# A change to a kernel

A Trainium2 kernel in raw Bass. Each change is traced through the code before it is run; then its result is given, and at the end why.

## The inputs

From the reference program:

~~~python
D_MODEL = 1024
BATCH = 1
SEQ = 256
DEPTH = 2
CTX_LEN = 256
GRID_W = 64
W_A = D_MODEL // 4
A_GROUPS = 4
A_CHUNK = 128
W_B = D_MODEL // 4
CONV_W = 3
HEAD_DIM = 64
W_C = D_MODEL // 2
N_HEADS = W_C // HEAD_DIM
N_KV = 2
WINDOW = 128
BLOCK = 128
MIX_WIDTH = W_A + W_B + W_C
ROPE_BASE = 10000.0
QUARTER = HEAD_DIM // 4
ATTN_SCALE = HEAD_DIM ** -0.5
EPS = 1e-6
SPLITS = (W_A, 2 * W_A, 2 * W_A + W_B, 2 * W_A + 2 * W_B, 2 * W_A + 3 * W_B,
          2 * W_A + 3 * W_B + W_C, 2 * W_A + 3 * W_B + W_C + N_KV * HEAD_DIM)
KV_START = 2 * W_A + 3 * W_B + W_C
IN_COLS = KV_START + 2 * N_KV * HEAD_DIM
N_EXPERTS = 16
N_GROUPS = 4
EXPERTS_PER_GROUP = N_EXPERTS // N_GROUPS
TOP_K = 2
D_EXPERT = 512
kernel_name = "hybrid_parallel_mixer_diffusion_trunk"
_drawn_inputs = setup_inputs
def setup_inputs(seed: int = 0) -> dict:
    key = jax.random.key(seed)
    ks = jax.random.split(key, 24)
    f32 = jnp.float32
    def nrm(k, shape, s):
        return jax.random.normal(k, shape, f32) * s
    return {
        "x": nrm(ks[0], (BATCH, SEQ, D_MODEL), 1.0),
        "c": nrm(ks[1], (BATCH, D_MODEL), 1.0),
        "ctx": nrm(ks[2], (BATCH, CTX_LEN, D_MODEL), 1.0),
        "c_ctx": nrm(ks[3], (D_MODEL,), 1.0),
        "w_mod": nrm(ks[4], (DEPTH, D_MODEL, 6 * D_MODEL), 0.5 * D_MODEL ** -0.5),
        "b_mod": nrm(ks[5], (DEPTH, 6 * D_MODEL), 0.02),
        "norm1_g": 1.0 + nrm(ks[6], (DEPTH, D_MODEL), 0.02),
        "norm2_g": 1.0 + nrm(ks[7], (DEPTH, D_MODEL), 0.02),
        "w_in": nrm(ks[8], (DEPTH, D_MODEL, IN_COLS), D_MODEL ** -0.5),
        "gmlp_g": 1.0 + nrm(ks[9], (DEPTH, W_A), 0.02),
        "w_s": nrm(ks[10], (DEPTH, A_GROUPS, A_CHUNK, A_CHUNK), A_CHUNK ** -0.5),
        "b_s": nrm(ks[11], (DEPTH, A_GROUPS, A_CHUNK), 0.02),
        "conv_w": nrm(ks[12], (DEPTH, CONV_W, W_B), CONV_W ** -0.5),
        "attn_sink": nrm(ks[13], (DEPTH, N_HEADS), 0.5),
        "w_out": nrm(ks[14], (DEPTH, MIX_WIDTH, D_MODEL), MIX_WIDTH ** -0.5),
        "router_w": nrm(ks[15], (D_MODEL, N_EXPERTS), D_MODEL ** -0.5),
        "router_b": nrm(ks[16], (N_EXPERTS,), 0.01),
        "w_gate": nrm(ks[17], (DEPTH, N_EXPERTS, D_MODEL, D_EXPERT), D_MODEL ** -0.5),
        "w_up": nrm(ks[18], (DEPTH, N_EXPERTS, D_MODEL, D_EXPERT), D_MODEL ** -0.5),
        "w_down": nrm(ks[19], (DEPTH, N_EXPERTS, D_EXPERT, D_MODEL), D_EXPERT ** -0.5),
        "final_g": 1.0 + nrm(ks[20], (D_MODEL,), 0.02),
    }
def setup_inputs(seed=0):
    import zlib
    import numpy as np
    out = dict(_drawn_inputs(seed))
    spreads = {}
    factors = {'gmlp_g': 6.049, 'b_s': 8.0, 'attn_sink': 21.756, 'final_g': 8.779}
    for name, (base, spread) in spreads.items():
        noise = np.random.default_rng([zlib.crc32(name.encode()), seed]).standard_normal(out[name].shape)
        drawn = base * np.exp(spread * noise) if base else spread * noise
        out[name] = __import__('jax').numpy.asarray(drawn.astype(out[name].dtype))
    for name, factor in factors.items():
        out[name] = (out[name] * factor).astype(out[name].dtype)
    return out
~~~

## The kernel

This version passes the check below. Parts that the changes do not touch are left out, as marked.

~~~python
from contextlib import ExitStack
import numpy as np
import concourse.bass as bass
from concourse import mybir
F32 = mybir.dt.float32
I32 = mybir.dt.int32
U32 = mybir.dt.uint32
ALU = mybir.AluOpType
ACT = mybir.ActivationFunctionType
AX = mybir.AxisListType.X
P = 128
MB = 1 << 20
# ... lines 13 to 23 stand in the diff
    tok = np.arange(2 * P, dtype=np.float32)
    inv = (ROPE_BASE ** (-np.arange(quarter, dtype=np.float32) / quarter)).astype(np.float32)
    ang = np.stack([np.floor(tok / GRID_W)[:, None] * inv, (tok % GRID_W)[:, None] * inv], axis=1)
    cos, sin = np.cos(ang), np.sin(ang)
    cos2 = np.stack([cos, cos], axis=2).reshape(2, P, head_dim)
    sin2 = np.stack([-sin, sin], axis=2).reshape(2, P, head_dim)
    i, j = np.arange(P)[:, None], np.arange(P)[None, :]
# ... lines 31 to 37 stand in the diff
    i, j = np.arange(P)[:, None], np.arange(P)[None, :]
    before = (np.arange(n_experts)[None, :] < np.arange(n_experts + 1)[:, None]).reshape(1, -1)
    return np.concatenate([i < j, np.ones((P, P)), np.tile(before, (P, 1))], axis=1).astype(np.float32)
class Stage:
    def __init__(self, sem, total):
        self.sem, self.total = sem, total
    def at(self, layer, n):
        return layer * self.total + n
# ... lines 46 to 54 left out
class Tally:
    def __init__(self, eng, sem):
        self.eng, self.sem, self.n = eng, sem, 0
# ... lines 58 to 61 left out
    def link(self, ins):
        self.eng.wait_ge(self.sem, self.inc(ins))
def hybrid_trunk(nc, x, c, ctx, c_ctx, w_mod, b_mod, norm1_g, norm2_g, w_in, gmlp_g, w_s, b_s,
                 conv_w, attn_sink, w_out, router_w, router_b, w_gate, w_up, w_down, final_g,
                 consts, rconsts, out):
    DEPTH, D, _ = w_mod.shape
    KD = D // P
    W_A = gmlp_g.shape[1]
    A_GROUPS = w_s.shape[1]
    NH = attn_sink.shape[1]
    HD = 64
    NKV = 2
    W_C = NH * HD
# ... lines 75 to 81 left out
    NE = w_gate.shape[1]
    FE = w_gate.shape[3]
# ... lines 84 to 94 stand in the diff
        def sb(name, shape, dt=F32):
            return es.enter_context(nc.sbuf_tensor(name, shape, dt))
        def sem(name):
            return es.enter_context(nc.semaphore(name))
        def lsem(name):
            return [sem(f"{name}_{l}") for l in range(DEPTH)]
        mod_d = nc.dram_tensor("mod_rows", [DEPTH, 2, MODW], F32).ap()
        hsort = nc.dram_tensor("h_by_expert", [NTILE * SLOTS, D], F32).ap()
        ysort = nc.dram_tensor("y_by_expert", [NTILE * SLOTS, D], F32).ap()
# ... lines 104 to 108 left out
        qkbuf = sb("qk_tokens", [P, NALL * (W_C + 256) + NALL * P])
        qtbuf = sb("q_k_transposed", [P, 4096])
        cst = sb("consts_sb", [P, N_CONST])
        mrow = sb("modulation_sums", [P, MH])
# ... lines 113 to 125 left out
        mx = sb("score_max", [P, NH])
        nmx = sb("minus_max", [P, 2, NH])
        rsum = sb("prob_sum", [P, 2, NH])
        esink = sb("sink_prob", [P, NH])
        rden = sb("inverse_sum", [P, NH])
# ... lines 131 to 137 stand in the diff
            return slot(n, 0, KD * FE).rearrange("p (k f) -> p k f", k=KD)
        def wup(n):
            return slot(n, KD * FE, KD * FE).rearrange("p (k f) -> p k f", k=KD)
        def wdown(n):
            return slot(n, 2 * KD * FE, KF * D).rearrange("p (k f) -> p k f", k=KF)
# ... lines 143 to 184 left out
        vv = qkbuf[:, NALL * QW:NALL * QW + NALL * P].rearrange("p (t n) -> p t n", t=NALL)
        vt = vbuf[:, :].rearrange("p (t n) -> p t n", t=NALL)
        yc = ybuf[:, :].rearrange("p (j t) -> p j t", j=2)
        rows = qtbuf[:, 0:P]
        ws_raw = qtbuf[:, P:P + 512].rearrange("p (h q) -> p h q", h=A_GROUPS)
# ... lines 190 to 203 stand in the diff
        s_rw = sem('s_router_weights')
        s_cvec = sem('s_cvec')
# ... lines 206 to 211 left out
        s_modw = [sem("s_modstored_even"), sem("s_modstored_odd")]
# ... lines 213 to 268 left out
        s_sig = Stage(sem("s_sigmoid"), 1)
        s_msk = Stage(sem("s_mask"), 1)
# ... lines 271 to 276 stand in the diff
        GATE, UP, DOWN = (0, 2), (1, 3), (4, 5)
# ... lines 278 to 291 stand in the diff
        s_yd = lsem('s_ystored')
        s_g2 = Stage(sem("s_g2"), 32)
# ... lines 294 to 302 left out
        s_yz = sem("s_ysort_rest")
        s_pl = sem("s_pool_chain")
        s_passed, s_pool_passed = sem("s_passed"), sem("s_pool_passed")
# ... lines 306 to 326 left out
        def n_stored(upto, parity):
            return sum(not turned(n) for n in range(parity, upto, 2))
# ... lines 329 to 348 left out
        def _(sp):
# ... lines 350 to 357 left out
            def load_win(l, g):
                c0, n = cols_of[g]
                window.room(n * 4 * D)
                window.started(n * 4 * D, s_win[g].sem, s_win[g].at(l, 16))
# ... lines 362 to 368 left out
            def load_small(l):
# ... lines 370 to 374 left out
                sp.dma_start(rows[0:MT_N1, :], b_mod[l, 0:2 * D].rearrange("(r p) -> r p", p=P)).then_inc(s_row.sem, 16)
                sp.dma_start(rows[MT_N1:MT_CONV, :], norm1_g[l].rearrange("(k p) -> k p", p=P)).then_inc(s_row.sem, 16)
                sp.dma_start(rows[MT_GMLP:N_ROWS, :], gmlp_g[l].rearrange("(j p) -> j p", p=P)).then_inc(s_row.sem, 16)
                sp.dma_start(rows[MT_CONV:MT_GMLP, :], conv_w[l].rearrange("w (j p) -> (w j) p", p=P)).then_inc(s_row.sem, 16)
            window = Window(sp, 4 * MB)
# ... lines 380 to 388 stand in the diff
                for i, (dst, src) in enumerate(expert_parts(l, e, n)):
                    if i not in parts:
                        continue
                    window.room(MB)
                    sp.dma_start(dst, src).then_inc(s_we[r][i], 16)
                    window.started(MB, s_we[r][i], weights_at(l, r, e // RING + 1))
            def load_expert_looped(l, e, n, use, first):
                r, q = n % RING, (n - 1) % RING
# ... lines 397 to 403 stand in the diff
                        sp.wait_ge(s_we[q][i + 3], before * 16 + weights_at(l, q, 0))
                    else:
                        sp.wait_ge(s_we[r][i - 3], use * 16 + weights_at(l, r, 0))
                    sp.dma_start(dst, src).then_inc(s_we[r][i], 16)
# ... lines 408 to 410 left out
            sp.dma_start(cst[:, :], consts).then_inc(s_const, 16)
# ... lines 412 to 432 left out
            for l in range(DEPTH):
# ... lines 434 to 444 left out
                for s in range(NT[l] // 2):
                    dst = cz(l).rearrange("p j t -> p (j t)") if s == 0 else ybuf[:, :]
# ... lines 447 to 464 left out
                sp.wait_ge(s_modw[1], 32 * n_stored(6 * l + 6, 1))
                for s in range(NT[l] // 2):
                    sp.dma_start(vbuf[:, :] if s == 0 else ybuf[:, :], mod_part(l, s, 5)).then_inc(s_g2.sem, 16)
                window.limit = 2 * MB
                load_expert(l, 2, l + 2, [i for i in range(4) if i not in early])
# ... lines 470 to 477 stand in the diff
                    for j in range(RING):
                        first = sp.value_load(tab[l][0:1, bass.ds(i * RING + (j + 1), 1)], min_val=0, max_val=NTILE)
                        load_expert_looped(l, i * RING + (RING + j), l + j, i + 2, first)
                first = sp.value_load(tab[l][0:1, NE - 3:NE - 2], min_val=0, max_val=NTILE)
                load_expert_looped(l, NE - 1, l + (NE - 1) % RING, (NE - 1) // RING + 1, first)
                if l + 1 < DEPTH:
                    window.flying = [(MB, s_we[(NE - 1 + l) % RING][i], weights_at(l, (NE - 1 + l) % RING, (NE - 1) // RING + 1))
                                     for i in range(3, 6)]
                    first = sp.value_load(tab[l][0:1, NE - 2:NE - 1], min_val=0, max_val=NTILE)
                    sp.wait_ge(s_d[l], first)
# ... lines 488 to 493 left out
                else:
                    sp.wait_ge(s_scat.sem, s_scat.at(l, 32 * NT[l]))
                    sp.dma_start(qtbuf[:, 0:D], final_g.partition_broadcast(P)).then_inc(s_fg, 16)
# ... lines 497 to 501 left out
        def _(pool):
            nc.gpsimd.memset(work(0, 9984, 256), 0.0).then_inc(s_sctz, 1)
            def store_mod(pieces):
                for n in pieces:
# ... lines 506 to 508 left out
                    for s in range(2):
                        a = 64 * (n % 2) + s
                        pool.dma_start(mod_d[n // 6, s, (n % 6) * D:(n % 6 + 1) * D].rearrange("(h n) -> h n", h=2),
                                       mrow[a:a + 64 - s:32, :], accum_op=ALU.add).then_inc(s_modw[n % 2], 16)
# ... lines 513 to 518 left out
            for l in range(DEPTH):
                if l == 0:
                    nc.gpsimd.memset(qtbuf[:, 2048:4096], 0.0).then_inc(s_kz.sem, 1)
                for t in range(NALL):
                    pool.wait_ge(s_ss.sem, s_ss.at(l, t + 1))
                    inv_root(st[:, 1, t:t + 1], st[:, 0, t:t + 1], D).then_inc(s_r1.sem, 1)
# ... lines 525 to 528 left out
                    pool.wait_ge(s_vs.sem, s_vs.at(l, t + 1))
                    inv_root(st[:, 5, t:t + 1], st[:, 4, t:t + 1], W_A).then_inc(s_rv.sem, 1)
# ... lines 531 to 572 stand in the diff
                        pool.indirect_dma_start(
                            out=ybuf2(t, k), out_offset=None, in_=ysort,
                            in_offset=bass.IndirectOffsetOnAxis(ap=posi[:, k, t:t + 1].bitcast(U32), axis=0)).then_inc(s_yg[t].sem, 16)
            for t in range(NX):
                pool.wait_ge(s_ssf, t + 1)
                inv_root(st[:, 1, t:t + 1], st[:, 0, t:t + 1], D).then_inc(s_rf, 1)
        @block.scalar
        def _(act):
            def copy_mod(piece):
# ... lines 582 to 584 left out
                if n_stored(piece, piece % 2) > 0:
                    act.wait_ge(s_modw[piece % 2], 32 * n_stored(piece, piece % 2))
                a = 64 * (piece % 2)
                nc.scalar.copy(mrow[a:a + 64, :], mod_bank(piece)[64 - a:128 - a, :]).then_inc(s_mh, 1)
            def columns1(l, t):
                act.wait_ge(s_ta.sem, s_ta.at(l, 2 * t + 1))
                bank, s = pb[4 + (2 * t) % 4], t // NX
                if l == 0:
                    ins = nc.scalar.copy(ht(l)[:, 0:HK, t * P:(t + 1) * P], bank[:, :].rearrange("p (k t) -> p k t", k=HK))
                else:
                    for k in range(HK):
                        ins = nc.scalar.activation(ht(l)[:, k, t * P:(t + 1) * P], bank[:, k * P:(k + 1) * P], ACT.Identity,
                                                   scale=a1t[:, s, k:k + 1], bias=sht[:, s, k:k + 1])
                ins.then_inc(s_tA.sem, 1)
            def copy_turned(piece):
                act.wait_ge(s_modt, n_turned(piece + 1))
                for s in range(2):
                    ins = nc.scalar.copy(modt[:, piece // 6, piece % 6, s, :].rearrange("p (h b) -> p h b", h=2),
# ... lines 603 to 610 left out
            for l in range(DEPTH):
# ... lines 612 to 628 left out
                if l == 0:
# ... lines 630 to 634 left out
                    for s in range(2):
                        for k in range(HK):
                            h = ht(l)[:, k, s * NX * P:(s + 1) * NX * P]
                            ins = nc.scalar.activation(h, h, ACT.Identity, scale=a1t[:, s, k:k + 1], bias=sht[:, s, k:k + 1])
                        ins.then_inc(s_hmA, 1)
                turning = None
                for n, (kind, i, eng) in enumerate(proj_jobs(l)):
# ... lines 642 to 651 left out
                    N = NT[l] * P
                    if kind == "q":
                        ins = nc.scalar.copy(qk[:, i, 0:W_C], bank[:, :])
                    elif kind == "v":
                        ins = nc.scalar.activation(vt[:, i, :], bank[:, 0:W_A], ACT.Gelu_apprx_tanh)
                    elif kind == "c":
                        ins = nc.scalar.copy(cz(l)[:, i, 0:N], bank[:, 0:N])
                    elif kind == "b":
                        ins = nc.scalar.copy(mixt(l)[:, 2 + i, 0:N], bank[:, 0:N])
                    else:
                        ins = nc.scalar.activation(mixt(l)[:, i, 0:N], bank[:, 0:N], ACT.Gelu_apprx_tanh)
# ... lines 663 to 701 left out
                def quarters(t):
# ... lines 703 to 705 left out
                    nc.scalar.copy(logit_quarters(l), pb[0][:, 0:P]).then_inc(s_lqc.sem, 1)
                act.wait_ge(s_rw, 32)
                def columns2(t):
# ... lines 709 to 711 left out
                    nc.scalar.copy(hr(l, t % 2)[:, 0:512], pb[4 + 2 * (t % 2)][:, :]).then_inc(s_h2A.sem, 1)
                for t in range(NT[l]):
                    act.wait_ge(s_ox.sem, s_ox.at(l, NT[l] + t + 1))
                    nc.scalar.activation(h2[:, t, :], xres[:, t, :], ACT.Square, accum_out=st[:, 2, t:t + 1]).then_inc(s_ss2.sem, 1)
# ... lines 716 to 720 left out
                nc.scalar.activation(esink[:, 0:1], rbb[:, 0:1], ACT.Sigmoid)
                columns2(NT[l] - 1)
# ... lines 723 to 743 stand in the diff
            for t in range(NX):
                act.wait_ge(s_comb.sem, s_comb.at(l, t + 1))
                nc.scalar.activation(hr(l, t), xres[:, t, :], ACT.Square, accum_out=st[:, 0, t:t + 1]).then_inc(s_ssf, 1)
        @block.tensor
        def _(pe):
            pe.wait_ge(s_const, 16)
            pe.wait_ge(s_cvec, 32)
            pe.transpose(pb[0][:, 0:16], work(0, 9216, 128)[0:16, :], ident[0:16, 0:16]).then_inc(s_ctp, 1)
            def modulate(m):
                piece, kh = m // 2, m % 2
                pe.wait_ge(s_wm[m % 4], 16 * (m // 4 + 1))
                if kh == 0 and piece >= 2:
                    pe.wait_ge(s_mr, piece if piece == NP - 1 else piece - 1)
# ... lines 757 to 770 left out
            for l in range(DEPTH):
# ... lines 772 to 808 left out
                for n, (kind, i, _) in enumerate(J):
# ... lines 810 to 823 left out
                            pe.wait_ge(s_pV.sem, s_pV.at(l, evacuated(J, n - 3, "V")))
                    N = cols_of[kind][1]
# ... lines 826 to 858 left out
                pe.wait_ge(s_pV.sem, s_pV.at(l, evacuated(J, len(J), "V")))
# ... lines 860 to 981 left out
                W = (NT[l] + 1) * NE
                pe.matmul(pb[1][:, 0:W], rc[:, R_BEFORE:R_BEFORE + P], chosen_experts(l)[:, 0:W], start=True, stop=False)
                for u in range(1, NT[l] + 1):
# ... lines 985 to 1051 stand in the diff
            link = dv.link
            V = nc.vector
            def rows1(l, t):
# ... lines 1055 to 1057 left out
                V.tensor_scalar(hr(l, t % 2), xres[:, t, :], st[:, 1, t:t + 1], None, ALU.mult).then_inc(s_hr.sem, 1)
            def add_mod(piece):
                dve.wait_ge(s_mh, piece + 1)
                a = 64 * (piece % 2)
                V.tensor_tensor(mrow[a:a + 64, :], mrow[a:a + 64, :], mod_bank(piece)[a:a + 64, :], ALU.add).then_inc(s_mr, 1)
            def layer_columns(l):
# ... lines 1064 to 1067 left out
                V.tensor_scalar(nsink[:, :], sinkb[:, :], -1.0, None, ALU.mult).then_inc(s_nsink.sem, 1)
# ... lines 1069 to 1075 left out
            def columns1(l, t):
                dve.wait_ge(s_ta.sem, s_ta.at(l, 2 * t + 2))
                bank, s = pb[4 + (2 * t + 1) % 4], t // NX
                if l == 0:
                    ins = V.tensor_copy(ht(l)[:, HK:KD, t * P:(t + 1) * P], bank[:, :].rearrange("p (k t) -> p k t", k=HK))
                else:
                    for k in range(HK):
                        kk = HK + k
                        ins = V.tensor_scalar(ht(l)[:, kk, t * P:(t + 1) * P], bank[:, k * P:(k + 1) * P],
                                              a1t[:, s, kk:kk + 1], sht[:, s, kk:kk + 1], ALU.mult, ALU.add)
                ins.then_inc(s_tV.sem, 1)
            def combine(l, t):
                dve.wait_ge(s_yg[t].sem, s_yg[t].at(l, 32))
                dve.wait_ge(s_yl.sem, s_yl.at(l, t + 1))
                lo, hi = ybuf2(t, 0), ybuf2(t, 1)
# ... lines 1091 to 1097 left out
            for l in range(DEPTH):
                J = proj_jobs(l)
                N = NT[l] * P
                if l == 0:
# ... lines 1102 to 1110 left out
                    for s in range(2):
                        for kk in range(HK, KD):
                            h = ht(l)[:, kk, s * NX * P:(s + 1) * NX * P]
                            ins = V.tensor_scalar(h, h, a1t[:, s, kk:kk + 1], sht[:, s, kk:kk + 1], ALU.mult, ALU.add)
# ... lines 1115 to 1276 left out
                T_, B = NT[l], NT[l] * NE // 4
# ... lines 1278 to 1283 left out
                nt_e, red = ra(12)[:, 16:32], ra(12)[:, 32:64]
# ... lines 1285 to 1291 left out
                def rank(dst, src, nb):
                    c4 = cmp_[:, 0:nb * 16].rearrange("p (b i j) -> p b i j", i=4, j=4)
                    v = src[:, 0:nb * 4].rearrange("p (b j) -> p b j", j=4)
                    for i in range(4):
                        if i > 0:
                            ins = V.tensor_tensor(c4[:, :, i, 0:i], v[:, :, i:i + 1].broadcast_to([P, nb, i]), v[:, :, 0:i], ALU.is_gt)
                        if i < 3:
                            ins = V.tensor_tensor(c4[:, :, i, i + 1:4], v[:, :, i:i + 1].broadcast_to([P, nb, 3 - i]), v[:, :, i + 1:4], ALU.is_ge)
# ... lines 1300 to 1308 left out
                V.scalar_tensor_tensor(out=chosen[:, 0:W].rearrange("p (b j) -> p b j", j=4), in0=kept[:, 0:W].rearrange("p (b j) -> p b j", j=4),
                                       scalar=2.0, in1=gone[:, 0:B].unsqueeze(2).broadcast_to([P, B, 4]),
                                       op0=ALU.is_lt, op1=ALU.mult).then_inc(s_msk.sem, 1)
                dve.wait_ge(s_msk.sem, s_msk.at(l, 1))
                link(V.tensor_tensor(gate[:, 0:W], chosen[:, 0:W], score_[:, 0:W], ALU.mult))
                link(V.tensor_reduce(red[:, 0:T_], t3(gate), AX, ALU.add))
# ... lines 1315 to 1322 stand in the diff
                link(V.tensor_reduce(nt_e, more, AX, ALU.add))
# ... lines 1324 to 1334 stand in the diff
                link(V.tensor_reduce(posf[:, 1, 0:T_], t3(posm), AX, ALU.max))
                link(V.tensor_reduce(posf[:, 0, 0:T_], t3(posm), AX, ALU.add))
                link(V.tensor_tensor(t3(himask), t3(posm), posf[:, 1, 0:T_].unsqueeze(2).broadcast_to([P, T_, NE]), ALU.is_equal))
# ... lines 1338 to 1368 stand in the diff
                for t in range(NT[l]):
                    combine(l, t)
                    if l + 1 < DEPTH:
# ... lines 1372 to 1377 left out
            for t in range(NX):
                dve.wait_ge(s_rf, t + 1)
                V.scalar_tensor_tensor(out=hr(l, t), in0=xres[:, t, :], scalar=st[:, 1, t:t + 1], in1=qtbuf[:, 0:D],
                                       op0=ALU.mult, op1=ALU.mult).then_inc(s_fin, 1)
# ... lines 1382 to 1404 left out
~~~

## The check

Each version is built for the chip and then run in the instruction-level simulator with its race detector on. The run must end, and the outputs must be finite and agree with the reference within bounds. A version can fail by a data race, a semaphore race, a deadlock, NaN or inf, wrong values, a read of memory that it has not written, or a refusal by the build. The simulator fills memory that was never written with NaN and refuses most reads of bytes that still belong to an earlier tile.

## Change 1, to the kernel above

~~~diff
--- before.py
+++ after.py
@@ -13,11 +13,11 @@
 EPS = 1e-6
 GRID_W = 64
 ROPE_BASE = 10000.0
-SLOTS = 64
+SLOTS = 32
 RING = 3
 MASKED = -1e30
 C_ID, C_COS, C_SIN, C_MASK, C_FOLD, C_COUNT = 0, 128, 256, 384, 640, 656
-N_CONST = 724
+N_CONST = 788
 R_BEFORE, R_ONES, R_PREFIX = 0, 128, 256
 def shape_constants(head_dim):
     quarter = head_dim // 4
@@ -31,7 +31,7 @@
     consts = np.concatenate([
         np.eye(P), cos2[0], cos2[1], sin2[0], sin2[1],
         np.where(j > i, MASKED, 0.0), np.where(i > j, MASKED, 0.0),
-        (i % 32 == np.arange(16)), np.tile(np.arange(SLOTS + 4), (P, 1)),
+        (i % 32 == np.arange(16)), np.tile(np.arange(P + 4), (P, 1)),
     ], axis=1).astype(np.float32)
     return consts
 def router_constants(n_experts):
@@ -84,11 +84,14 @@
     KF = FE // P
     NX, NALL = 2, 4
     MODW = 6 * D
-    NTILE = 2 * NALL * P // SLOTS + NE
+    NTILE = 2 * NALL * P // SLOTS + 2 * NE + 4
+    AHEAD = P // SLOTS
+    Q = D // AHEAD
     NP = 6 * DEPTH
     HK = KD // 2
     MH = D // 2
     FIRST = 4
+    NZ = NTILE * SLOTS // P
     NT = [NALL if l < DEPTH - 1 else NX for l in range(DEPTH)]
     es = ExitStack()
     with es:
@@ -131,7 +134,7 @@
         posf = sb("slot_numbers_f", [P, 2, NALL])
         posi = sb("slot_numbers", [P, 2, NALL], I32)
         wtk = sb("gate_weights", [P, 2, NALL])
-        tab = [sb(f"first_tile_{l}", [1, 32], I32) for l in range(DEPTH)]
+        tab = [mrow[0:1, 32 * l:32 * l + 32].bitcast(I32) for l in range(DEPTH)]
         def slot(n, a=0, m=SLOT):
             return big[:, (n % RING) * SLOT + a:(n % RING) * SLOT + a + m]
         def wgate(n):
@@ -190,14 +193,17 @@
         qT = qtbuf[:, 0:2048].rearrange("p (b t) -> p b t", b=4)
         kz = qtbuf[:, 2048:4096].rearrange("p (z v t) -> p z v t", z=2, v=NKV)
         h2 = qtbuf[:, :].rearrange("p (t n) -> p t n", t=NALL)
-        hrow = qkbuf[0:SLOTS, 0:1024]
-        hTe = qkbuf[:, 1024:1536].rearrange("p (k s) -> p k s", k=KD)
-        sg = qkbuf[SLOTS:P, 1536:2048]
-        ae = qkbuf[0:SLOTS, 2048:2560]
-        aTe = qkbuf[:, 2560:2816].rearrange("p (k s) -> p k s", k=KF)
-        ysb = qkbuf[:, 2816:3328]
-        picked = qkbuf[:, 2560:2816].rearrange("p (t s) -> p t s", t=NALL)
-        same = qkbuf[:, 2816:3328].rearrange("p (k t s) -> p k t s", k=2, t=NALL)
+        hring = qkbuf[:, 0:AHEAD * Q]
+        hcur = qkbuf[:, 1024:1280]
+        hTe = qkbuf[:, 1280:1536]
+        sg = qkbuf[2 * SLOTS:P, 1536:1792]
+        ae = qkbuf[0:2 * SLOTS, 1536:1792]
+        aTe = qkbuf[:, 1792:1920]
+        ysb = qkbuf[:, 1920:2176]
+        picked = qkbuf[:, 1536:2048].rearrange("p (t s) -> p t s", t=NALL)
+        zeros = qkbuf[:, 2560:3584]
+        def in_blocks(ap, n):
+            return ap.rearrange("p (i b) -> p b i", b=n)
         ident = cst[:, C_ID:C_ID + P]
         pb = [es.enter_context(nc.psum_tensor(f"bank{i}", [P, 512], F32)) for i in range(8)]
         s_const = sem('s_const')
@@ -271,6 +277,7 @@
         s_pre = Stage(sem("s_prefix"), 1)
         s_slot = Stage(sem("s_slot_numbers"), 1)
         s_pos = Stage(sem("s_pos"), 1)
+        s_tab = Stage(sem("s_first_tiles"), 1)
         s_zeros = sem('s_zeros')
         s_hz = sem('s_hsort_zero')
         s_scat = Stage(sem("s_scatter"), 128)
@@ -278,14 +285,16 @@
         s_we = [[sem(f"s_expert_{r}_{i}") for i in range(6)] for r in range(RING)]
         def weights_at(l, r, use):
             return (l * len(range(r, NE, RING)) + use) * 16
-        s_pick = Stage(sem('s_first_rows_picked'), 1)
+        s_pick = Stage(sem('s_first_rows_chosen'), 4)
+        s_first = Stage(sem('s_first_rows_picked'), 2)
+        s_firstV = Stage(sem('s_first_rows_copiedV'), 2)
+        s_firstA = Stage(sem('s_first_rows_copiedA'), 1)
         s_hrow = lsem('s_hrow')
-        s_hTp = lsem('s_hTp')
+        s_hc = lsem('s_hrow_staged')
         s_hT = lsem('s_hT')
         s_gu = lsem('s_gateup')
         s_si = lsem('s_silu')
         s_a = lsem('s_a')
-        s_at = lsem('s_aTp')
         s_aT = lsem('s_aT')
         s_d = lsem('s_down')
         s_y = lsem('s_y')
@@ -380,9 +389,13 @@
             def expert_parts(l, e, n):
                 gate, up, down = (w_gate, wgate(n), KD), (w_up, wup(n), KD), (w_down, wdown(n), KF)
                 for (w, d, k), hf in ((gate, 0), (up, 0), (gate, 1), (up, 1), (down, 0), (down, 1)):
-                    rows_ = slice(hf * k // 2 * P, (hf + 1) * k // 2 * P)
-                    src = (w[l, e, rows_, :].rearrange("(k p) n -> p k n", p=P) if isinstance(e, int)
-                           else w[l, bass.ds(e, 1), rows_, :].rearrange("a (k p) n -> p (a k) n", p=P))
+                    part = slice(hf * k // 2, (hf + 1) * k // 2)
+                    if k == KD:
+                        src = (w[l, e].rearrange("(p k) n -> p k n", p=P)[:, part, :] if isinstance(e, int)
+                               else w[l, bass.ds(e, 1)].rearrange("a (p k) n -> p a k n", p=P)[:, 0, part, :])
+                    else:
+                        src = (w[l, e].rearrange("(g c k) n -> c g k n", c=2, k=k)[:, :, part, :] if isinstance(e, int)
+                               else w[l, bass.ds(e, 1)].rearrange("a (g c k) n -> a c g k n", c=2, k=k)[0, :, :, part, :])
                     yield d[:, hf * k // 2:(hf + 1) * k // 2, :], src
             def load_expert(l, e, n, parts=range(6)):
                 r = n % RING
@@ -397,7 +410,7 @@
                 before = use if n > l else use - 1
                 for i, (dst, src) in enumerate(expert_parts(l, e, n)):
                     if i == 0:
-                        sp.wait_ge(s_gu[l], first * 2)
+                        sp.wait_ge(s_gu[l], first)
                     elif i == 4:
                         sp.wait_ge(s_d[l], first)
                     if i < 3:
@@ -470,8 +483,8 @@
                 sp.wait_ge(s_pos.sem, s_pos.at(l, 1))
                 load_expert(l, 2, l + 2, DOWN)
                 if l + 1 < DEPTH:
-                    sp.wait_ge(s_hTp[l], 1)
-                    sp.wait_ge(s_hrow[l], 16)
+                    sp.wait_ge(s_first.sem, s_first.at(l, 2))
+                    sp.wait_ge(s_scat.sem, s_scat.at(l, 32 * NT[l]))
                     load_small(l + 1)
                 window.limit = 4 * MB
                 with sp.Fori(0, (NE - 1) // RING - 1) as i:
@@ -531,42 +544,38 @@
                 if l == 0:
                     store_mod(range(4, 10))
                     store_mod(range(10, 12))
-                    zeros = qkbuf[SLOTS:P, 1024:2048]
                     pool.wait_ge(s_ot.sem, s_ot.at(0, NALL))
                     nc.gpsimd.memset(zeros, 0.0).then_inc(s_zeros, 1)
                     pool.wait_ge(s_zeros, 1)
-                    for n in range(NTILE):
-                        pool.dma_start(hsort[n * SLOTS:(n + 1) * SLOTS, :], zeros).then_inc(s_hz, 16)
+                    for n in range(NZ):
+                        pool.dma_start(hsort[n * P:(n + 1) * P, :], zeros).then_inc(s_hz, 16)
+                    for n in range(2 * NE * SLOTS // P, NZ):
+                        pool.dma_start(ysort[n * P:(n + 1) * P, :], zeros).then_inc(s_yz, 16)
                 for t in range(NT[l]):
                     pool.wait_ge(s_ss2.sem, s_ss2.at(l, t + 1))
                     inv_root(st[:, 3, t:t + 1], st[:, 2, t:t + 1], D).then_inc(s_r2.sem, 1)
                 if l == 0:
-                    pool.wait_ge(s_hz, 16 * NTILE)
+                    pool.wait_ge(s_hz, 16 * NZ)
+                    pool.wait_ge(s_yz, 16 * (NZ - 2 * NE * SLOTS // P))
+                pool.wait_ge(s_tab.sem, s_tab.at(l, 1))
+                rest = pool.value_load(tab[l][0:1, NE + 1:NE + 2], min_val=2 * NE - 2, max_val=NTILE - 10)
                 pool.wait_ge(s_slot.sem, s_slot.at(l, 1))
-                pool.sem_inc(s_pool_passed, 1)
                 for t in range(NT[l]):
                     for k in range(2):
                         pool.indirect_dma_start(
                             out=hsort, out_offset=bass.IndirectOffsetOnAxis(ap=posi[:, k, t:t + 1].bitcast(U32), axis=0),
                             in_=h2[:, t, :], in_offset=None).then_inc(s_scat.sem, 16)
                 pool.wait_ge(s_scat.sem, s_scat.at(l, 32 * NT[l]))
-                pool.wait_ge(s_pos.sem, s_pos.at(l, 1))
-                total = pool.value_load(tab[l][0:1, NE:NE + 1], min_val=NE, max_val=NTILE - 1)
-                pool.dma_start(hrow, hsort[SLOTS:2 * SLOTS, :]).then_inc(s_hrow[l], 16)
-                if l == 0:
-                    lacking = pool.value_load(tab[l][0:1, NE + 1:NE + 2], min_val=1, max_val=NTILE - NE)
-                    with pool.Fori(0, lacking) as i:
-                        pool.dma_start(ysort[bass.ds((i * -1 + (NTILE - 1)) * SLOTS, SLOTS), :],
-                                       hsort[bass.ds((i * -1 + (NTILE - 1)) * SLOTS, SLOTS), :]).then_inc(s_yz, 16)
-                with pool.Fori(1, total) as T:
-                    pool.wait_ge(s_hTp[l], T + 1)
-                    pool.dma_start(hrow, hsort[bass.ds((T + 1) * SLOTS, SLOTS), :]).then_inc(s_hrow[l], 16)
+                with pool.Fori(0, (rest + 1) >> 1) as n:
+                    pool.wait_ge(s_hc[l], n * 2 + 2)
+                    for i in range(2):
+                        pool.dma_start(hring[:, bass.ds(((n & 1) * 2 + i) * Q, Q)],
+                                       hsort[bass.ds((n * 2 + (AHEAD + i)) * SLOTS, SLOTS), :].rearrange("s (q n) -> q s n", q=AHEAD)
+                                       ).then_inc(s_hrow[l], 16)
+                    pool.wait_ge(s_hrow[l], n * 32 + 32)
                 if l + 1 < DEPTH:
                     nc.gpsimd.memset(qtbuf[:, 2048:4096], 0.0).then_inc(s_kz.sem, 1)
-                if l == 0:
-                    pool.wait_ge(s_yz, lacking * 16)
-                pool.wait_ge(s_hrow[l], total * 16)
-                pool.wait_ge(s_yd[l], total * 32 + 32)
+                pool.wait_ge(s_yd[l], rest * 16 + 48)
                 pool.sem_inc(s_pool_passed, 1)
                 for t in range(NT[l]):
                     for k in range(2):
@@ -723,21 +732,46 @@
                 quarters(NT[l] - 1)
                 act.wait_ge(s_lg.sem, s_lg.at(l, NT[l]))
                 nc.scalar.activation(work(l, rt0, 16 * NT[l]), pb[1][:, 0:16 * NT[l]], ACT.Sigmoid).then_inc(s_sig.sem, 1)
-                act.wait_ge(s_pos.sem, s_pos.at(l, 1))
-                total = act.value_load(tab[l][0:1, NE:NE + 1], min_val=NE, max_val=NTILE - 1)
+                act.wait_ge(s_tab.sem, s_tab.at(l, 1))
+                rest = act.value_load(tab[l][0:1, NE + 1:NE + 2], min_val=2 * NE - 2, max_val=NTILE - 10)
                 act.sem_inc(s_y[l], 1)
-                act.sem_inc(s_yd[l], 32)
-                with act.Fori(0, total) as T:
-                    for hf in range(2):
-                        act.wait_ge(s_gu[l], T * 2 + (hf + 1))
-                        nc.scalar.activation(sg[:, hf * 256:(hf + 1) * 256], pb[hf][0:SLOTS, 0:256], ACT.Silu).then_inc(s_si[l], 1)
+                act.sem_inc(s_yd[l], 16)
+                act.wait_ge(s_yz, 16 * (NZ - 2 * NE * SLOTS // P))
+                def silu(T):
+                    act.wait_ge(s_gu[l], T + 1)
+                    nc.scalar.activation(sg, pb[0][0:2 * SLOTS, 0:Q], ACT.Silu).then_inc(s_si[l], 1)
+                def stage(T, src):
+                    act.wait_ge(s_hT[l], T)
+                    nc.scalar.copy(hcur, src).then_inc(s_hc[l], 1)
+                def store_rows(T):
                     act.wait_ge(s_d[l], T + 1)
-                    act.wait_ge(s_yd[l], T * 32 + 32)
-                    nc.scalar.copy(ysb, pb[4][:, :]).then_inc(s_y[l], 1)
+                    act.wait_ge(s_yd[l], T * 16 + 16)
+                    nc.scalar.copy(ysb, pb[4][:, 0:Q]).then_inc(s_y[l], 1)
                     act.wait_ge(s_y[l], T + 2)
-                    for hf in range(2):
-                        act.dma_start(ysort[bass.ds(T * SLOTS, SLOTS), hf * 512:(hf + 1) * 512],
-                                      ysb[hf * SLOTS:(hf + 1) * SLOTS, :]).then_inc(s_yd[l], 16)
+                    act.dma_start(ysort[slice(0, SLOTS) if isinstance(T, int) else bass.ds(T * SLOTS, SLOTS), :].rearrange("s (q n) -> q s n", q=AHEAD),
+                                  ysb).then_inc(s_yd[l], 16)
+                act.wait_ge(s_first.sem, s_first.at(l, 1))
+                for T in range(AHEAD):
+                    dst = hcur if T == 0 else hring[:, T * Q:(T + 1) * Q]
+                    for q in range(2):
+                        ins = nc.scalar.copy(dst[q * SLOTS:(q + 1) * SLOTS, :], pb[6][T * SLOTS:(T + 1) * SLOTS, q * Q:(q + 1) * Q])
+                    if T == 0:
+                        ins.then_inc(s_hc[l], 1)
+                ins.then_inc(s_firstA.sem, 1)
+                act.wait_ge(s_firstA.sem, s_firstA.at(l, 1))
+                act.wait_ge(s_firstV.sem, s_firstV.at(l, 2))
+                stage(1, hring[:, Q:2 * Q])
+                silu(0)
+                stage(2, hring[:, 2 * Q:3 * Q])
+                silu(1)
+                stage(3, hring[:, 3 * Q:4 * Q])
+                store_rows(0)
+                with act.Fori(0, rest) as n:
+                    silu(n + 2)
+                    act.wait_ge(s_hrow[l], (n >> 1) * 32 + 32)
+                    stage(n + 4, hring[:, bass.ds((n & (AHEAD - 1)) * Q, Q)])
+                    store_rows(n + 1)
+                store_rows(rest + 1)
                 for t in range(2):
                     scale_low(l, t)
             l = DEPTH - 1
@@ -985,67 +1019,54 @@
                     mm = pe.matmul(pb[1][:, u * NE:W], rc[:, R_ONES:R_ONES + P], chosen_experts(l)[:, 0:W - u * NE],
                                    start=False, stop=(u == NT[l]))
                 mm.then_inc(s_pre.sem, 1)
-                def turn_rows():
+                def arrived(n, part, use):
+                    pe.wait_ge(s_we[n % RING][part], use * 16 + weights_at(l, n % RING, 0))
+                def gate_up(T, n, use, first):
+                    pe.wait_ge(s_hT[l], T + 1)
+                    if not isinstance(T, int):
+                        pe.wait_ge(s_a[l], T)
                     for k in range(KD):
-                        mm = pe.transpose(pb[5][:, k * SLOTS:(k + 1) * SLOTS], hrow[:, k * P:(k + 1) * P], ident[0:SLOTS, 0:SLOTS])
-                    mm.then_inc(s_hTp[l], 1)
-                def tile(T, n, use):
-                    def arrived(part):
-                        pe.wait_ge(s_we[n % RING][part], use * 16 + weights_at(l, n % RING, 0))
-                    pe.wait_ge(s_hT[l], T + 1)
-                    def gate_up(hf, ks):
-                        for k in ks:
-                            if hf == 0 and k % HK == 0:
-                                arrived(2 * (k // HK))
-                                arrived(2 * (k // HK) + 1)
-                            for r, w in ((0, wgate(n)), (1, wup(n))):
-                                mm = pe.matmul(pb[hf][64 * r:64 * r + 64, 0:256], hTe[:, k, :], w[:, k, hf * 256:(hf + 1) * 256],
-                                               start=(k == 0), stop=(k == KD - 1), tile_position=(0, 64 * r))
-                        if k == KD - 1:
-                            mm.then_inc(s_gu[l], 1)
-                    def turn_a(hf):
-                        pe.wait_ge(s_a[l], T * 2 + (hf + 1))
-                        pe.sem_inc(s_passed, 1)
-                        for k in range(2):
-                            mm = pe.transpose(pb[2 + hf][:, k * SLOTS:(k + 1) * SLOTS], ae[:, (2 * hf + k) * P:(2 * hf + k + 1) * P],
-                                              ident[0:SLOTS, 0:SLOTS])
-                        mm.then_inc(s_at[l], 1)
-                    def down(hf):
-                        pe.wait_ge(s_aT[l], T * 2 + (hf + 1))
-                        arrived(4 + hf)
-                        for k in (2 * hf, 2 * hf + 1):
-                            for r in range(2):
-                                mm = pe.matmul(pb[4][64 * r:64 * r + 64, :], aTe[:, k, :], wdown(n)[:, k, r * 512:(r + 1) * 512],
-                                               start=(k == 0), stop=(k == KF - 1), tile_position=(0, 64 * r))
-                        return mm
-                    gate_up(0, range(KD))
-                    gate_up(1, range(KD // 2))
-                    turn_a(0)
-                    gate_up(1, range(KD // 2, KD))
+                        if first and k % HK == 0:
+                            arrived(n, 2 * (k // HK), use)
+                            arrived(n, 2 * (k // HK) + 1, use)
+                        for g in range(4):
+                            w, f = (wgate(n), wup(n))[g // 2], (g % 2) * Q
+                            mm = pe.matmul(pb[0][32 * g:32 * g + 32, 0:Q], hTe[:, k * SLOTS:(k + 1) * SLOTS],
+                                           w[:, k, f:f + Q], start=(k == 0), stop=(k == KD - 1), tile_position=(0, 32 * g))
+                    mm.then_inc(s_gu[l], 1)
+                def down(T, n, use, first):
+                    pe.wait_ge(s_aT[l], T + 1)
                     pe.wait_ge(s_y[l], T + 1)
-                    down(0)
-                    turn_a(1)
-                    pe.wait_ge(s_hrow[l], T * 16 + 16)
-                    pe.sem_inc(s_passed, 1)
-                    turn_rows()
-                    mm = down(1)
+                    for k in range(KF):
+                        if first and k % 2 == 0:
+                            arrived(n, 4 + k // 2, use)
+                        for g in range(4):
+                            mm = pe.matmul(pb[4][32 * g:32 * g + 32, 0:Q], aTe[:, k * SLOTS:(k + 1) * SLOTS],
+                                           wdown(n)[:, k, g * Q:(g + 1) * Q], start=(k == 0), stop=(k == KF - 1), tile_position=(0, 32 * g))
                     mm.then_inc(s_d[l], 1)
-                def expert(e, use, n):
-                    lo = pe.value_load(tab[l][0:1, bass.ds(e, 1)], min_val=0, max_val=NTILE)
-                    hi = pe.value_load(tab[l][0:1, bass.ds(e + 1, 1)], min_val=0, max_val=NTILE)
-                    with pe.Fori(lo, hi) as T:
-                        tile(T, n, use)
-                pe.wait_ge(s_pick.sem, s_pick.at(l, 1))
-                for k in range(KD):
-                    for t in range(NT[l]):
-                        mm = pe.matmul(pb[5][:, k * SLOTS:(k + 1) * SLOTS], h2[:, t, k * P:(k + 1) * P], picked[:, t, :],
-                                       start=(t == 0), stop=(t == NT[l] - 1))
-                mm.then_inc(s_hTp[l], 1)
-                pe.wait_ge(s_pos.sem, s_pos.at(l, 1))
-                with pe.Fori(0, (NE - 1) // RING) as i:
-                    for j in range(RING):
-                        expert(i * RING + j, i + 1, l + j)
-                expert(NE - 1, (NE - 1) // RING + 1, NE - 1 + l)
+                def later_tiles(lo, hi, n, use):
+                    with pe.Fori(lo + 1, hi) as T:
+                        gate_up(T, n, use, False)
+                        down(T - 1, n, use, True)
+                def first_tile_index(e):
+                    return pe.value_load(tab[l][0:1, e:e + 1], min_val=2, max_val=NTILE - 8)
+                pe.wait_ge(s_tab.sem, s_tab.at(l, 1))
+                hi = first_tile_index(1)
+                for t in range(NT[l]):
+                    pe.wait_ge(s_pick.sem, s_pick.at(l, t + 1))
+                    for hf in range(2):
+                        mm = pe.matmul(pb[6 + hf][:, :], picked[:, t, :], h2[:, t, hf * MH:(hf + 1) * MH], start=(t == 0), stop=(t == NT[l] - 1))
+                        if t == NT[l] - 1:
+                            mm.then_inc(s_first.sem, 1)
+                gate_up(0, l, 1, True)
+                later_tiles(0, hi, l, 1)
+                for e in range(1, NE):
+                    lo = hi
+                    gate_up(lo, l + e, e // RING + 1, True)
+                    hi = first_tile_index(e + 1)
+                    down(lo - 1, l + e - 1, (e - 1) // RING + 1, False)
+                    later_tiles(lo, hi, l + e, e // RING + 1)
+                down(hi - 1, NE - 1 + l, (NE - 1) // RING + 1, False)
         @block.vector
         def _(dve):
             dv = Tally(dve, s_dv)
@@ -1315,8 +1336,8 @@
                 link(V.reciprocal(red[:, 0:T_], red[:, 0:T_]))
                 link(V.tensor_tensor(t3(gate), t3(gate), red[:, 0:T_].unsqueeze(2).broadcast_to([P, T_, NE]), ALU.mult))
                 dve.wait_ge(s_pre.sem, s_pre.at(l, 1))
-                k8 = cst[:, C_COUNT + 1:C_COUNT + NT[l] * P // SLOTS]
-                nk = NT[l] * P // SLOTS - 1
+                k8 = cst[:, C_COUNT + 2:C_COUNT + NT[l] * P // SLOTS]
+                nk = NT[l] * P // SLOTS - 2
                 more = cmp_[:, 0:NE * nk].rearrange("p (e k) -> p e k", k=nk)
                 link(V.scalar_tensor_tensor(out=more, in0=k8.unsqueeze(1).broadcast_to([P, NE, nk]), scalar=float(SLOTS),
                                             in1=pb[1][:, W:W + NE].unsqueeze(2).broadcast_to([P, NE, nk]), op0=ALU.mult, op1=ALU.is_lt))
@@ -1324,11 +1345,13 @@
                 dve.wait_ge(s_rc.sem, s_rc.at(l, 16))
                 pf3 = pref.rearrange("p (a b) -> p a b", b=NE)
                 rc3 = work(l, 9216, 528)[:, R_PREFIX:R_PREFIX + (NE + 1) * NE].rearrange("p (a b) -> p a b", b=NE)
-                link(V.scalar_tensor_tensor(out=pf3, in0=nt_e.unsqueeze(1).broadcast_to([P, NE + 1, NE]), scalar=1.0, in1=rc3,
+                link(V.scalar_tensor_tensor(out=pf3, in0=nt_e.unsqueeze(1).broadcast_to([P, NE + 1, NE]), scalar=2.0, in1=rc3,
                                             op0=ALU.add, op1=ALU.mult))
                 link(V.tensor_reduce(start_, pf3, AX, ALU.add))
+                for q in range(2):
+                    dve.wait_ge(s_modw[q], 32 * n_stored(NP, q))
                 V.tensor_copy(tab[l][0:1, 0:NE + 1], start_[0:1, :])
-                V.tensor_scalar(tab[l][0:1, NE + 1:NE + 2], start_[0:1, NE:NE + 1], -1.0, float(NTILE), ALU.mult, ALU.add)
+                V.tensor_scalar(tab[l][0:1, NE + 1:NE + 2], start_[0:1, NE:NE + 1], -2.0, None, ALU.add).then_inc(s_tab.sem, 1)
                 link(V.scalar_tensor_tensor(out=t3(posm), in0=start_[:, 0:NE].unsqueeze(1).broadcast_to([P, T_, NE]), scalar=float(SLOTS),
                                             in1=t3(pb[1][:, :]), op0=ALU.mult, op1=ALU.add))
                 link(V.scalar_tensor_tensor(out=posm[:, 0:W], in0=posm[:, 0:W], scalar=1.0, in1=chosen[:, 0:W], op0=ALU.add, op1=ALU.mult))
@@ -1338,31 +1361,56 @@
                 link(V.tensor_tensor(posf[:, 0, 0:T_], posf[:, 0, 0:T_], posf[:, 1, 0:T_], ALU.subtract))
                 V.tensor_scalar(posi[:, :, 0:T_], posf[:, :, 0:T_], -1.0, None, ALU.add).then_inc(s_slot.sem, 1)
                 dve.wait_ge(s_slot.sem, s_slot.at(l, 1))
-                for k in range(2):
-                    ins = V.tensor_tensor(same[:, k, 0:T_, :], cst[:, C_COUNT + 1:C_COUNT + 1 + SLOTS].unsqueeze(1).broadcast_to([P, T_, SLOTS]),
-                                          posf[:, k, 0:T_].unsqueeze(2).broadcast_to([P, T_, SLOTS]), ALU.is_equal)
+                counts = cst[:, C_COUNT + 1:C_COUNT + 1 + P]
+                for t in range(T_):
+                    ins = V.tensor_scalar(picked[:, t, :], counts, posf[:, 0, t:t + 1], None, ALU.is_equal)
                 link(ins)
-                V.tensor_tensor(picked[:, 0:T_, :], same[:, 0, 0:T_, :], same[:, 1, 0:T_, :], ALU.add).then_inc(s_pick.sem, 1)
+                for t in range(T_):
+                    V.scalar_tensor_tensor(out=picked[:, t, :], in0=counts, scalar=posf[:, 1, t:t + 1], in1=picked[:, t, :],
+                                           op0=ALU.is_equal, op1=ALU.add).then_inc(s_pick.sem, 1)
                 link(V.tensor_tensor(posm[:, 0:W], himask[:, 0:W], gate[:, 0:W], ALU.mult))
                 link(V.tensor_tensor(gate[:, 0:W], gate[:, 0:W], posm[:, 0:W], ALU.subtract))
                 link(V.tensor_reduce(wtk[:, 1, 0:T_], t3(posm), AX, ALU.add))
                 V.tensor_reduce(wtk[:, 0, 0:T_], t3(gate), AX, ALU.add).then_inc(s_pos.sem, 1)
-                def copy_rows(count):
-                    dve.wait_ge(s_hTp[l], count)
-                    V.tensor_copy(hTe, pb[5][:, :].rearrange("p (k s) -> p k s", k=KD)).then_inc(s_hT[l], 1)
-                dve.wait_ge(s_pos.sem, s_pos.at(l, 1))
-                total = dve.value_load(tab[l][0:1, NE:NE + 1], min_val=NE, max_val=NTILE - 1)
-                if l == 0:
-                    dve.wait_ge(s_hz, 16 * NTILE)
-                copy_rows(1)
-                with dve.Fori(0, total) as T:
-                    for hf in range(2):
-                        dve.wait_ge(s_si[l], T * 2 + (hf + 1))
-                        V.tensor_tensor(ae[:, hf * 256:(hf + 1) * 256], sg[:, hf * 256:(hf + 1) * 256], pb[hf][SLOTS:P, 0:256],
-                                        ALU.mult).then_inc(s_a[l], 1)
-                        dve.wait_ge(s_at[l], T * 2 + (hf + 1))
-                        V.tensor_copy(aTe[:, 2 * hf:2 * hf + 2, :], pb[2 + hf][:, 0:2 * SLOTS].rearrange("p (k s) -> p k s", k=2)).then_inc(s_aT[l], 1)
-                    copy_rows(T + 2)
+                def first_rows(T):
+                    dst = hcur if T == 0 else hring[:, T * Q:(T + 1) * Q]
+                    for q in range(2, AHEAD):
+                        ins = V.tensor_copy(dst[q * SLOTS:(q + 1) * SLOTS, :], pb[7][T * SLOTS:(T + 1) * SLOTS, (q - 2) * Q:(q - 1) * Q])
+                    return ins
+                def turn_rows(T):
+                    dve.wait_ge(s_hc[l], T + 1)
+                    V.transpose(hTe.rearrange("p (b s) -> p b s", b=KD), in_blocks(hcur, KD)).then_inc(s_hT[l], 1)
+                def product(T):
+                    dve.wait_ge(s_si[l], T + 1)
+                    V.tensor_tensor(ae, sg, pb[0][2 * SLOTS:P, 0:Q], ALU.mult).then_inc(s_a[l], 1)
+                    dve.wait_ge(s_a[l], T + 1)
+                def turn_a():
+                    for c in range(2):
+                        ins = V.transpose(aTe[c * 2 * SLOTS:(c + 1) * 2 * SLOTS, :].rearrange("p (k s) -> p k s", k=KF),
+                                          in_blocks(ae, KD)[:, c * KF:(c + 1) * KF, :])
+                    ins.then_inc(s_aT[l], 1)
+                dve.wait_ge(s_first.sem, s_first.at(l, 2))
+                first_rows(0).then_inc(s_firstV.sem, 1)
+                dve.wait_ge(s_firstV.sem, s_firstV.at(l, 1))
+                turn_rows(0)
+                for T in range(1, AHEAD):
+                    ins = first_rows(T)
+                ins.then_inc(s_firstV.sem, 1)
+                dve.wait_ge(s_tab.sem, s_tab.at(l, 1))
+                rest = dve.value_load(tab[l][0:1, NE + 1:NE + 2], min_val=2 * NE - 2, max_val=NTILE - 10)
+                for T in range(2):
+                    dve.wait_ge(s_gu[l], T + 1)
+                    turn_rows(T + 1)
+                    product(T)
+                    if T > 0:
+                        dve.wait_ge(s_d[l], T)
+                    turn_a()
+                with dve.Fori(0, rest) as n:
+                    dve.wait_ge(s_gu[l], n + 3)
+                    turn_rows(n + 3)
+                    product(n + 2)
+                    dve.wait_ge(s_d[l], n + 2)
+                    turn_a()
                 if l + 1 < DEPTH:
                     layer_columns(l + 1)
                 dve.wait_ge(s_g2.sem, s_g2.at(l, 16 * (NT[l] // 2)))
~~~

### Trace

1. Hunks in order.
 - Constants: SLOTS 64→32, N_CONST 724→788, the count row goes to `P + 4` entries.
 - Sizes: NTILE = 32 + 32 + 4 = 68, AHEAD = 4, Q = 256, NZ = 17.
 - `tab` moves into `mrow`; the scratch views in `qkbuf` are laid out anew; semaphores are added and dropped.
 - SP: weight rows are permuted, and the `s_gu` wait drops its factor 2.
 - Pool: zeroing, row prefetch ring, final wait. Act: silu, stage and store pipeline. PE: picks, gate_up and down with four column tiles. DVE: counting by two tiles minimum, picks, 32x32 transposes.

2. Constants and space. 656 + 132 = 788. `cst` grows by 64·4 = 256 bytes per partition; the two removed [1,32] int tensors gave 128 bytes each. The sum is unchanged.

3. Tile counts. `nt_e` counts k from 2 to 15 with 32k < count (nk = 14, 224 columns; `cmp_` already holds 16·16 for `rank`). With scalar 2.0 an expert has max(2, ceil(c/32)) tiles. An expert holds at most 512 tokens, so two full experts give 16+16+28 = 60 tiles, and three sharing 1024 give 31+3+26 = 60. Thus rest = total − 2 lies in 30..58, equal to `min_val=2 * NE - 2` and `max_val=NTILE - 10`; 60 is `NTILE - 8`. The bounds hold.

4. `tab` in `mrow`: can a modulation store still read those bytes? DVE waits `s_modw[q]` for all stored pieces of both parities before `V.tensor_copy(tab[l]...)`. Pieces turned by PE precede the `s_pre` matmul in PE order, as far as printed, and DVE waits `s_pre`. The consumers wait `s_tab`, or `s_pos` on SP, which DVE raises later. Layer 1 uses columns 32 to 49. Closed.

5. Zeroing. `zeros` is columns 2560:3584, and the buffer is 4·768+512 = 3584 wide. It now covers `vv`; Pool waits `s_ot` for all four tiles, after the value products. 17·128 = 2176 = 68·32 rows of `hsort`; `ysort` pieces 8..16 cover rows 1024 up. Rows below are the 32 tiles that always run. Act waits `s_yz` before its stores. The removed DVE wait on `s_hz` protected views that overlapped the old zeros; the new views end at 2176, so nothing overlaps.

6. Does the weight permutation match the transpose? hcur[q·32+s, i·8+b] holds d = q·256+i·8+b. The block transpose puts it at partition q·32+i, block b. The gate rows load as `(p k)`, d = 8p+k, and 8(q·32+i)+b is the same. For `ae`, f = g'·256+i·8+c·4+k goes to partition c·64+g'·32+i; `(g c k) n -> c g k n` puts row g·8+c·4+k at partition c·64+g, with g = g'·32+i. They agree. `ysb` partition 32g+s, column n, is stored through `s (q n) -> q s n`, which also agrees. The DMA sides have unequal ranks ([128,256] against [4,32,256]) but equal element order; whether the builder objects, no printed line says.

7. First rows. `picked[:, t, :]` is 1 where a 1-based slot equals 1..128, so banks 6 and 7 give tiles 0..3, each 512 columns. Act writes quarters 0 and 1 from bank 6, DVE quarters 2 and 3 from bank 7, different banks. DVE waits `s_first` 2, Act waits 1, which covers bank 6. The in-place second pick follows `link(ins)`. `s_pick` reaches 4 in layer 0 and 6 in layer 1, where `at(1, 2)` = 6.

8. Prefetch ring. Pool n=0 waits `s_hc` 2 (tiles 0, 1 staged) and fills blocks 0, 1 with tiles 4, 5. n=1 waits 4 and fills blocks 2, 3. n=2 waits 6 and refills 0, 1, after tiles 4, 5 are staged. Act's trip n waits (n>>1)·32+32 and reads block n&3. Pool waits for both DMAs before its next pair, so the count cannot be filled by later pieces; the Trainium skill warns of exactly that when two DMAs share a semaphore. For rest=31 Pool runs 16 trips and loads through tile 35; Act stages through 34.

9. Pipeline, first trips. gate_up(0) needs hT 1. gate_up(1) needs hT 2 and a 1. DVE T=0: gu 1, turn_rows(1) with hc 2, product(0), turn_a. down(0): aT 1, y 1 from `sem_inc`. gate_up(2): hT 3 needs stage(2), which needs hT 2; a 2 needs silu(1). down(1): aT 2, y 2 from store_rows(0), which waits d 1. No cycle appears. Middle trip: Act silu(n+2), stage(n+4) on hT n+4, supplied by turn_rows(n+3) after gu n+3; store(n+1) on d n+2. Last: n=rest−1 needs hT rest+3, and turn_rows(rest+2) runs after gu rest+2, the last gate_up. The final store waits d rest+2. `s_yd` ends at 16+16(rest+2) = 16·rest+48, Pool's value.

10. Buffer reuse. Bank 0: gate_up(T) waits `s_a` T, and product follows silu. `sg`: silu(T) needs gate_up(T), hence product(T−1). `hTe`: turn_rows(T) follows gu T. `aTe`: turn_a(T) waits d T. Bank 4: down(T) waits y T+1. `ysb`: the copy waits `s_yd`. `picked` overlaps `sg`, `aTe` and `ysb`, but their writes follow gate_up(0), behind the pick matmuls in PE order. The four groups in one bank lie in different 32-partition quadrants, and the Trainium skill's PSUM page makes start clearing per bank and quadrant.

11. Weights. Each expert has at least two tiles, so the loop in `later_tiles` runs at least once and its down waits the arrival; the trailing `first=False` down reuses that. SP waits gu ≥ first, now one increment per tile, and d ≥ first before the down halves. gate_up of expert e−2 before down of e−3 needs loads that waited only on e−5, so there is no cycle. Lines 488 to 493 are left out.

12. `qtbuf` reuse: SP waits `s_first` 2 and all scatters before `load_small`. Pool's memset follows `s_hc` ≥ 2, which Act raises after `s_firstV` 2, hence after both halves of `h2` are read. The dropped Act wait on `s_pos` is covered, since `s_firstV` comes later in DVE order than `wtk`.

13. Forecast: no fault found. The riskiest new access is Pool's write into `hring`, closed by `pool.wait_ge(s_hc[l], n * 2 + 2)`. What remains is the builder's acceptance of the unequal DMA ranks, the strided transposes and the many register loads on PE. A pass is the likelier result.

Verdict before the run: it passes the check (chance of passing: 76 in 100).

### Result

The version failed with a data race.

~~~text
RaceCondition: Single-core race (core 0)
WRITE(qk_tokens) without proper synchronization with prior op READ(qk_tokens) which is DVE instruction #292, but this WRITE is only synchronized with DVE instructions through #291.
Prior Instruction I-8211 : DVE StreamTranspose wait:S[s_a_0]>=1 out=[dt.float32@qk_tokens_set+1792:[[3584, 64], [1, 128]]] in=[dt.float32@qk_tokens_set+1536:[[3584, 64], [1, 4], [8, 32]]] 
Current Instruction I-8217 : DVE TensorTensor wait:S[s_silu_0]>=2 out=[dt.float32@qk_tokens_set+1536:[[3584, 64], [1, 256]]] in=[dt.float32@qk_tokens_set+230912:[[3584, 64], [1, 256]], dt.float32@bank0_set+32768:[[512, 64], [1, 256]]] op=AluOpType.mult  update:S[s_a_0]++1
~~~

## Trying a fix

The prior read, DVE #292 (I-8211), is the first transpose of `turn_a()` for tile 0: it reads `ae` at column 1536. I-8217 is the multiply of `product(1)`, which rewrites `ae` after `s_silu_0` >= 2. DVE is known complete only through #291, the product of tile 0. `silu(1)` follows `gate_up(1)`, which waits for `s_a` and not for `s_aT`. In the loop, `gate_up(n+2)` likewise precedes `down(n+1)`, so neither `s_gu` nor `s_si` orders the product after the previous transposes, and the wait on `s_d` comes after the product. The change's one-buffer `ae` with this pipeline set it off. A repair here is to make each product after the first wait for `s_aT` >= T, raised by the second transpose. Inside `product` this covers tile 1 and all loop trips, and leaves `turn_rows` ahead of it unheld.

~~~diff
--- before.py
+++ after.py
@@ -1383,4 +1383,6 @@
                 def product(T):
                     dve.wait_ge(s_si[l], T + 1)
+                    if not isinstance(T, int) or T > 0:
+                        dve.wait_ge(s_aT[l], T)
                     V.tensor_tensor(ae, sg, pb[0][2 * SLOTS:P, 0:Q], ALU.mult).then_inc(s_a[l], 1)
                     dve.wait_ge(s_a[l], T + 1)
~~~

Before product T, exactly T calls of `turn_a` have been issued, so `s_aT` reaches T without help from the new product and no cycle forms. The increment sits on the second transpose, later in DVE order than #292, so both reads are covered. No space or count changes. `hTe`, `aTe`, `hcur` and `sg` each already have an ordering wait. A second fault in the ring, the weight loads or the values could still show. Chance of passing: 77 in 100.

The patched version passed the check.

The run confirms that this one race was the only fault the check had to report; the patched version was not run on a chip. The patch cures the fault. It gives up only letting a product start before the previous transposes end. A wait at the end of `turn_a` would also do, but would hold `turn_rows` too.

## Why change 1 failed

The deciding rule shows in the message: a DVE write after an earlier DVE compute instruction's read of the same bytes needs a wait or an explicit drain; queue order does not count. Before the change PE read `ae`, and `dve.wait_ge(s_at[l], T * 2 + (hf + 1))` put each read ahead of the next tile's write.

A chip would likely be unharmed. `turn_rows(2)` lies between; its output starts in quadrant 0, turn_a's last output in quadrant 2. By the Trainium skill's VectorE page (a model), such an instruction is held until every earlier Vector instruction finishes. On a chip: not run.

The trace in hindsight. Step 10 failed by omission. It tests `sg`, `hTe`, `aTe`, bank 4, `ysb` and `picked`, but never `ae`, whose reader moved from PE to DVE in this change. Step 9 even lists "product(0), turn_a" and asks only about deadlock.

The diff deletes `s_at` with its wait; the trace noted the dropped `s_hz` and `s_pos` waits but not this one. Printed code showed the need: `product` itself ends with `dve.wait_ge(s_a[l], T + 1)` ahead of a same-engine read, `link` waits after each chained DVE operation, and `s_aT` was waited on only by PE. Step 13's residual doubts (DMA ranks, strided transposes, register loads) were not what failed, and neither was the write into `hring` that it called the riskiest new access; the patched version keeps them all and passes.

To carry over. When a change moves a buffer's reader onto the engine that rewrites it and deletes the old reader's semaphore, check that a wait, direct or through another engine, or an explicit drain orders the next write after the new reader's completion; for this race detector program order on DVE is not enough.
